# Sliding-window copy: a preliminary phase of overlapping loads, stores and direct copies on the scalar DMA queue, counted on one semaphore

A Trainium2 kernel in Tile, reviewed for correctness before it was run.

## The reference

~~~python
import numpy as np
def setup_inputs():
    batch, length, dim = (32, 4096, 256)
    window_size = 64
    stride = 32
    return {'x': np.random.randn(batch, length, dim).astype(np.float32), 'window_size': window_size, 'stride': stride}
def reference(x: np.ndarray, window_size: int, stride: int) -> np.ndarray:
    batch, length, dim = x.shape
    n_windows = (length - window_size) // stride + 1
    result = np.zeros((batch, n_windows, window_size, dim), dtype=np.float32)
    for i in range(n_windows):
        start = i * stride
        result[:, i] = x[:, start:start + window_size].copy()
    return result
import numpy as _np_drawn
_drawn = setup_inputs
def setup_inputs():
    _np_drawn.random.seed(210685406)
    return _drawn()
~~~

## The kernel before

This version passed the check below.

~~~python
from contextlib import ExitStack
import concourse.bass as bass
import concourse.tile as tile
from concourse import mybir
from concourse._compat import with_exitstack
DIRECT, IN, OUT = 32768, 16384, 16384
class Copier:
    def __init__(self, x, out, B, L, D, W, S, n_win):
        assert W == 2 * S and L % S == 0
        self.x, self.out = x, out
        self.B = B
        self.blk = S * D
        self.nb = L // S
        self.nw = n_win
    def xap(self, block, dims):
        return bass.AP(self.x.tensor, self.x.offset + block * self.blk, dims)
    def oap(self, half_window, dims):
        return bass.AP(self.out.tensor, self.out.offset + half_window * self.blk, dims)
    def windows(self, q, b, w0, n, half=None, piece=DIRECT):
        blk = self.blk
        row = [1, 2 * blk if half is None else blk]
        h = half or 0
        return q.dma_start(
            out=self.oap((b * self.nw + w0) * 2 + h, [[2 * blk, n], row]),
            in_=self.xap(b * self.nb + w0 + h, [[blk, n], row]),
            max_dma_last_dim=piece,
        )
    def load(self, q, t, b, c, rows):
        p, step, n, unit = rows
        return q.dma_start(
            out=t[p : p + (n - 1) * step + 1 : step, :],
            in_=self.xap(b * self.nb + c + p // unit, [[step // unit * self.blk, n], [1, self.blk]]),
            max_dma_last_dim=IN,
        )
    def store(self, q, t, b, c, rows, half):
        p, step, n, unit = rows
        w = b * self.nw + c + p // unit - half
        return q.dma_start(
            out=self.oap(2 * w + half, [[2 * step // unit * self.blk, n], [1, self.blk]]),
            in_=t[p : p + (n - 1) * step + 1 : step, :],
            max_dma_last_dim=OUT,
        )
class Staging:
    def __init__(self, c, tc, pool, dtype, items, bufs):
        self.c, self.items = c, items
        self.tiles = [pool.tile([128, c.blk], dtype, name=f"xb{i}") for i in range(bufs)]
        self.loaded = [tc.alloc_semaphore(f"loaded{i}") for i in range(bufs)]
        self.stored = [tc.alloc_semaphore(f"stored{i}") for i in range(bufs)]
        self.spilt = tc.alloc_semaphore("spilt")
        self.ended = tc.alloc_semaphore("ended")
        self.count = {sem: 0 for sem in (*self.loaded, *self.stored, self.spilt, self.ended)}
        self.after_load, self.after_store = {}, {}
    def issue(self, dma, sem):
        dma.then_inc(sem, 16)
        self.count[sem] += 16
    def load(self, q, g):
        i = g % len(self.tiles)
        b = self.items[g]
        if self.count[self.stored[i]]:
            q.wait_ge(self.stored[i], self.count[self.stored[i]])
        parts = [(k, 4, 32, 1) for k in range(4)] if g == 0 else [(0, 1, 128, 1)]
        for rows in parts:
            self.issue(self.c.load(q, self.tiles[i], b, 0, rows), self.loaded[i])
        self.after_load[g] = self.count[self.loaded[i]]
    def put(self, q, g, part, half, sem):
        k, n = part
        i = g % len(self.tiles)
        self.issue(self.c.store(q, self.tiles[i], self.items[g], 0, (k, n, 128 // n, 1), half), sem)
    def store(self, q, g):
        i = g % len(self.tiles)
        q.wait_ge(self.loaded[i], self.after_load[g])
        for half in (0, 1):
            n = 2 if (2 * g + half) % 4 < 2 else 1
            for k in range(n):
                self.put(q, g, (k, n), half, self.stored[i])
        self.after_store[g] = self.count[self.stored[i]]
    def store_pair(self, q, g):
        for k in (g, g + 1):
            q.wait_ge(self.loaded[k % len(self.tiles)], self.after_load[k])
        even, odd = (0, 2), (1, 2)
        for k, part, half in ((g, even, 1), (g, odd, 0), (g + 1, odd, 0), (g + 1, even, 1)):
            self.put(q, k, part, half, self.spilt)
        self.put(q, g, even, 0, self.ended)
        q.wait_ge(self.spilt, self.count[self.spilt])
        for k, part, half in ((g + 1, even, 0), (g, odd, 1), (g + 1, odd, 1)):
            self.put(q, k, part, half, self.ended)
    def wait_stored(self, q, g):
        if g in self.after_store:
            q.wait_ge(self.stored[g % len(self.tiles)], self.after_store[g])
        else:
            q.wait_ge(self.spilt, self.count[self.spilt])
    def run(self, q):
        bufs = len(self.tiles)
        for first in range(0, len(self.items), bufs):
            group = range(first, min(first + bufs, len(self.items)))
            for g in group:
                self.load(q, g)
            pair = group[-1] == len(self.items) - 1
            for g in group[:-2] if pair else group:
                self.store(q, g)
            if pair:
                self.store_pair(q, group[-2])
@with_exitstack
def kernel_body(
    ctx: ExitStack,
    tc: tile.TileContext,
    x: bass.AP,
    window_size: bass.AP,
    stride: bass.AP,
    out: bass.AP,
):
    nc = tc.nc
    W, S = int(window_size), int(stride)
    B, L, D = x.shape
    n_win = (L - W) // S + 1
    assert out.shape == (B, n_win, W, D)
    c = Copier(x, out, B, L, D, W, S, n_win)
    staged = [1, 4, 7, 10, 13, 16, 19, 22, 24, 26, B - 3, B - 2]
    place = {b: g for g, b in enumerate(staged)}
    direct = [b for b in range(B) if b not in staged]
    pool = ctx.enter_context(tc.tile_pool(name="xb", bufs=1))
    st = Staging(c, tc, pool, x.dtype, staged, 6)
    ring_d, ring_s, ring_r = nc.sync, nc.scalar, nc.gpsimd
    done = tc.alloc_semaphore("done")
    rest = tc.alloc_semaphore("rest")
    back = tc.alloc_semaphore("back")
    total = {done: 0, rest: 0, back: 0}
    def count(dma, sem):
        dma.then_inc(sem, 16)
        total[sem] += 16
    def blocks(part):
        for b, w, half in part:
            count(c.windows(ring_d, b, w, 16, half), done)
    def remainder(i, b, w, n, half=None, piece=DIRECT):
        count(c.windows(ring_r, b, w, n, half, piece), back if i == len(direct) - 4 and n == 15 else rest)
    first, last = 48, B - 1
    halves = [(b, w + (15 if w >= first else 0), half) for b in direct for w in range(0, 112, 16) for half in (0, 1)]
    spoilt = {(b + d, 0 if d > 0 else c.nw - 16, 0 if d > 0 else 1): g for b, g in place.items() for d in (1, -1) if b + d in direct}
    halves = [h for h in halves if h not in spoilt]
    spoilt = sorted(spoilt, key=spoilt.get)
    with tc.tile_critical():
        st.run(ring_s)
        pairs = iter([(first + d, half) for d in (0, 2) for half in (0, 1)])
        for i, b in enumerate(direct[:-1]):
            if i in (12, 15, 17, 18):
                w, half = next(pairs)
                remainder(i, last, w, 2, half, DIRECT // 2)
            if i == len(direct) - 2:
                remainder(i, last, first + 4, 11)
            remainder(i, b, first, 15, piece=DIRECT // 2 if i in (0, 1, 2, 7, 11, 15) else DIRECT)
        ring_r.drain()
        blocks(halves[:1])
        ring_d.wait_ge(back, 16)
        blocks(halves[1:])
        for h in spoilt:
            b = h[0] + (-1 if h[1] == 0 else 1)
            st.wait_stored(ring_d, place[b])
            blocks([h])
        total[st.ended] = st.count[st.ended]
        for sem, n in total.items():
            ring_d.wait_ge(sem, n)
_INS = ['x', 'window_size', 'stride']
_OUTS = [((32, 127, 64, 256), 'float32')]
_NUMBERS = {'window_size': 64, 'stride': 32}
def kernel(**inputs):
    import numpy as _np
    import concourse.bacc as _bacc
    import concourse.tile as _tile
    from concourse import mybir as _mybir
    from concourse.bass_utils import run_bass_kernel_spmd as _run
    nc = _bacc.Bacc("TRN2", target_bir_lowering=False, num_devices=1)
    arrays, args = {}, []
    for name in _INS:
        if name in _NUMBERS:
            args.append(_NUMBERS[name])
            continue
        a = _np.ascontiguousarray(inputs[name])
        if a.dtype.kind in "iu":
            a = a.astype(_np.int64)
        arrays[f"in_{name}_dram"] = a
        args.append(nc.dram_tensor(f"in_{name}_dram", a.shape, _mybir.dt.from_np(a.dtype), kind="ExternalInput").ap())
    for i, (shape, dtype) in enumerate(_OUTS):
        dt = _mybir.dt.from_np(_np.dtype(dtype))
        args.append(nc.dram_tensor(f"out_{i}_dram", shape, dt, kind="ExternalOutput").ap())
    with _tile.TileContext(nc) as tc:
        kernel_body(tc, *args)
    r = _run(nc, [arrays], core_ids=[0])
    got = tuple(r.results[0][f"out_{i}_dram"] for i in range(len(_OUTS)))
    return got[0]
~~~

## The change

Before the windowed copy begins, the scalar queue runs a series of transfers with different row counts: loads into the first staging tile, stores from it, and direct DRAM copies. Each, apart from the full 128-row reload, is followed by fifteen short strips of 1 to 15 rows over the first 512 columns of the same region. Every strip carries the same values as the transfer it overlaps, so the results are unchanged and the series exercises how transfers of different widths follow one another on one queue. The `seen` semaphore closes each group, and the other two queues wait for its total before the unchanged copy starts.

~~~diff
--- before.py
+++ after.py
@@ -137,9 +137,35 @@
     halves = [(b, w + (15 if w >= first else 0), half) for b in direct for w in range(0, 112, 16) for half in (0, 1)]
     spoilt = {(b + d, 0 if d > 0 else c.nw - 16, 0 if d > 0 else 1): g for b, g in place.items() for d in (1, -1) if b + d in direct}
     halves = [h for h in halves if h not in spoilt]
     spoilt = sorted(spoilt, key=spoilt.get)
+    seen = tc.alloc_semaphore("seen")
+    tests = 0
     with tc.tile_critical():
+        t, b = st.tiles[0], staged[0]
+        def strips(make):
+            for k in range(1, 16):
+                make(k).then_inc(seen, 16)
+        def settle(n):
+            nonlocal tests
+            tests += n
+            ring_s.wait_ge(seen, tests * 16)
+        for n in (128, 127, 120, 112):
+            c.load(ring_s, t, b, 0, (0, 1, n, 1)).then_inc(seen, 16)
+            strips(lambda k: ring_s.dma_start(out=t[:k, :512], in_=c.xap(b * c.nb, [[c.blk, k], [1, 512]])))
+            settle(16)
+        c.load(ring_s, t, b, 0, (0, 1, 128, 1)).then_inc(seen, 16)
+        settle(1)
+        for n in (112, 127, 126, 125, 120, 119, 104, 63, 31):
+            c.store(ring_s, t, b, 0, (0, 1, n, 1), 0).then_inc(seen, 16)
+            strips(lambda k: ring_s.dma_start(out=c.oap(2 * b * c.nw, [[2 * c.blk, k], [1, 512]]), in_=t[:k, :512]))
+            settle(16)
+        for n in (127, 31, 30, 15):
+            c.windows(ring_s, 0, 0, n, 0).then_inc(seen, 16)
+            strips(lambda k: ring_s.dma_start(out=c.oap(0, [[2 * c.blk, k], [1, 512]]), in_=c.xap(0, [[c.blk, k], [1, 512]])))
+            settle(16)
+        for q in (ring_d, ring_r):
+            q.wait_ge(seen, tests * 16)
         st.run(ring_s)
         pairs = iter([(first + d, half) for d in (0, 2) for half in (0, 1)])
         for i, b in enumerate(direct[:-1]):
             if i in (12, 15, 17, 18):
~~~

## The check

The check is the build for the chip, then a run in the instruction-level simulator with its race detector on. The run must end, and the outputs must be finite and agree with the reference within bounds. The ways it can end:

A. it passes
B. a data race: two accesses to the same memory (SBUF, PSUM or DRAM) that nothing orders, a PSUM bank conflict among them
C. a semaphore race: a wait that different increments can meet, or an increment or clear that is not ordered with a wait and can change what the wait sees
D. deadlock or hang: instructions wait on each other for ever, whether the build finds the cycle, the simulator stops, or the run times out
E. NaN or inf turns up in an output or on the way
F. wrong values: finite, but they differ from the reference by more than the check allows
G. a read of memory that was never written or still holds another tile's data, or an access out of bounds
H. the build refuses the kernel: no space, an operand or instruction that the hardware rules do not allow, or a check of the builder such as low-precision accumulation
I. the chip stops the program with an error

## The review, before the run

**Overlapping writes inside one group (highest risk).** In the first new loop, `c.load(ring_s, t, b, 0, (0, 1, n, 1))` writes `t[0:n, 0:8192]`. The next fifteen DMAs write `t[:k, :512]` for k = 1 to 15. No wait stands between the load and the strips, or between one strip and the next. The only wait is `settle(16)`, after all sixteen have been issued.

Row 0, columns 0 to 511, therefore has sixteen writers in flight. They share the issuing queue, `ring_s`, but no wait stands between them.

The Trainium skill's DMA page says that two DMAs on one queue, even on one SDMA engine, are not ordered in their writes; only the completion semaphore orders them. The same page makes the engine count the largest k up to 16 that divides the outer dims:
- A 128-row load spreads over 16 engines.
- A 127-row load uses one engine.
- A strip of 7 rows uses 7 engines.

The load and its strips therefore split the same rows differently. A given row can be written by one engine in the load and by another in the strip, so ring order does not cover the pair either.

The second loop repeats this in DRAM. `c.store(..., (0, 1, n, 1), 0)` writes half 0 of windows 0 to n-1 of batch 1. The strips write `c.oap(2 * b * c.nw, [[2 * c.blk, k], [1, 512]])`, which is the start of those same rows. The third loop does it at `c.oap(0, ...)` against `c.windows(ring_s, 0, 0, n, 0)`.

Equal values hide the overlap from a comparison with the reference, but a race detector looks at accesses and ordering.

The old code handles this case differently. `store_pair` rewrites spilt rows on the same queue and places `q.wait_ge(self.spilt, self.count[self.spilt])` between the two writes. `load` waits for `stored[i]` before it reuses a tile, also on the same queue. Nothing in the old version relies on queue order for an overlap.

**Semaphore `seen`.** The groups contribute 4·16 + 1 + 9·16 + 4·16 = 273 DMAs, so the total is 4368. Each `settle` asks for the full sum issued so far, so no partial set of completions can meet it. `done` already reaches 280·16 = 4480, so the size is not new. Counts are safe.

**Between groups.** Each group ends in a wait on the issuing queue, so group n+1 cannot overlap group n. The full 128-row reload has its own `settle(1)` before any store reads `t`. Safe.

**Hand-over to the old code.** `st.run(ring_s)` starts after the last `settle` on its own queue, so its reload of tile 0 is ordered after the reads and writes of the new phase. `ring_d` and `ring_r` wait for `tests * 16` before they write batch 0. Safe.

**Bounds and uninitialised reads.** The largest store is 127 rows from window 0 of batch 1, which stays inside that batch. The direct copies cover at most 127 windows of batch 0. The first load fills all 128 partitions. Safe.

**Values.** Each strip's source matches its destination row: block r of x for partition r, and the same block for half 0 of window r. The old path later rewrites every output row. Safe.

**Python scoping.** The lambdas run at once inside `strips`, so the later rebinding of `b` does no harm. `nonlocal tests` is legal in a nested function.

**Build and deadlock.** The shapes are plain two-dimensional fp32 patterns with contiguous rows, and no dtype is cast. All waits follow their increments in issue order on `ring_s`, which waits on nothing else in this phase.

**Least trusted place.** The first load of 128 rows followed by the strip `t[:1, :512]`, and then each strip against the next. This passes only if the detector treats one issuing queue as fully in order whatever the transfer shape.

Chances: A 19%, B 74%, C 3%, D 1%, E 0.5%, F 0.5%, G 0.5%, H 1%, I 0.5%.

Forecast: B

## The result

The version failed with a data race.

~~~text
RaceCondition: Single-core race (core 0)
WRITE(xb0_58) without proper synchronization with prior op WRITE(xb0_58) that updates seen to 16, but this WRITE only waited on seen >= 0. Both are SDMA packets (numbered per (queue, engine) ring, over the whole run, in the order their producers registered them): prior is packets on HWDGE queue of Activation (qActDynamicHW) engines 0,1,2,3,4,5,6,7,8,9,10,11,12,13,14,15 (#0 on engine 0); current is packets on HWDGE queue of Activation (qActDynamicHW) engines 0 (#1 on engine 0): same ring (engine 0), but no packet from #0 up to (not including) #1 carries DMB or WB, and a bit on the later packet  [cut]
Prior Instruction I-66 : ACT DMACopy out=[dt.float32@xb0_58_set:[[8192, 128], [4096, 2], [1, 4096]]] in=[dt.float32@in_x_dram_set+1048576:[[8192, 128], [4096, 2], [1, 4096]]] queue=qActDynamicHW mode=Copy oob_is_err=True cce_op=AluOpType.bypass single_packet=False ant_dge_precooked=True  update:S[seen]+=16
Current Instruction I-67 : ACT DMACopy out=[dt.float32@xb0_58_set:[[8192, 1], [1, 512]]] in=[dt.float32@in_x_dram_set+1048576:[[512, 1], [1, 512]]] queue=qActDynamicHW mode=Copy oob_is_err=True cce_op=AluOpType.bypass single_packet=False ant_dge_precooked=True  update:S[seen]+=16
~~~

## The repair

A later version passed the same check. Against the failing version:

~~~diff
--- before.py
+++ after.py
@@ -141,7 +141,9 @@
     seen = tc.alloc_semaphore("seen")
     tests = 0
     with tc.tile_critical():
-        t, b = st.tiles[0], staged[0]
+        t, u, b = st.tiles[0], st.tiles[1], staged[0]
+        def scrap(k):
+            return bass.AP(out.tensor, out.offset + 2 * staged[1] * c.nw * c.blk + 512 * k, [[2 * c.blk, k], [1, 512]])
         def strips(make):
             for k in range(1, 16):
                 make(k).then_inc(seen, 16)
@@ -151,17 +153,17 @@
             ring_s.wait_ge(seen, tests * 16)
         for n in (128, 127, 120, 112):
             c.load(ring_s, t, b, 0, (0, 1, n, 1)).then_inc(seen, 16)
-            strips(lambda k: ring_s.dma_start(out=t[:k, :512], in_=c.xap(b * c.nb, [[c.blk, k], [1, 512]])))
+            strips(lambda k: ring_s.dma_start(out=u[:k, 512 * k : 512 * k + 512], in_=c.xap(b * c.nb, [[c.blk, k], [1, 512]])))
             settle(16)
         c.load(ring_s, t, b, 0, (0, 1, 128, 1)).then_inc(seen, 16)
         settle(1)
         for n in (112, 127, 126, 125, 120, 119, 104, 63, 31):
             c.store(ring_s, t, b, 0, (0, 1, n, 1), 0).then_inc(seen, 16)
-            strips(lambda k: ring_s.dma_start(out=c.oap(2 * b * c.nw, [[2 * c.blk, k], [1, 512]]), in_=t[:k, :512]))
+            strips(lambda k: ring_s.dma_start(out=scrap(k), in_=t[:k, :512]))
             settle(16)
         for n in (127, 31, 30, 15):
             c.windows(ring_s, 0, 0, n, 0).then_inc(seen, 16)
-            strips(lambda k: ring_s.dma_start(out=c.oap(0, [[2 * c.blk, k], [1, 512]]), in_=c.xap(0, [[c.blk, k], [1, 512]])))
+            strips(lambda k: ring_s.dma_start(out=scrap(k), in_=c.xap(0, [[c.blk, k], [1, 512]])))
             settle(16)
         for q in (ring_d, ring_r):
             q.wait_ge(seen, tests * 16)
~~~

## Which parts matter

Each of these was run through the same check:

- only the part of the repair at lines 144 to 144 (from `t, b = st.tiles[0], staged[0]`) of the failing version: failed with a data race, as before
- the repair without its part at lines 154 to 154 (from `strips(lambda k: ring_s.dma_start(out=t[:k, :512], in_=c.xap(b * c.nb,`) of the failing version: failed with a data race, as before
- the repair without its part at lines 160 to 160 (from `strips(lambda k: ring_s.dma_start(out=c.oap(2 * b * c.nw, [[2 * c.blk,`) of the failing version: failed with a data race ("RaceCondition: Single-core race (core 0) / WRITE(out_0_dram) without proper synchronization with prior op WRITE(out_0_dram) that updates seen to 1056, but this WRITE only waited on seen >= 1040. Both are SDMA packets (numbered per (queue, engine) ring, over the whole run, in the order their producers registered them): prior is packets on HWDGE queue of Activation (qActDynamicHW) engines 0,1,2,3,4,5,6,7,8,9,10,11,12,13,14,15 (#65 on engine 0); current is packets on HWDGE queue of Activation (qActDynamicHW) engines 0 (#66 on engine 0): same ring (engine 0)")
- the repair without its part at lines 164 to 164 (from `strips(lambda k: ring_s.dma_start(out=c.oap(0, [[2 * c.blk, k], [1, 51`) of the failing version: failed with a data race ("RaceCondition: Single-core race (core 0) / WRITE(out_0_dram) without proper synchronization with prior op WRITE(out_0_dram) that updates seen to 3360, but this WRITE only waited on seen >= 3344. Both are SDMA packets (numbered per (queue, engine) ring, over the whole run, in the order their producers registered them): prior is packets on HWDGE queue of Activation (qActDynamicHW) engines 0 (#209 on engine 0); current is packets on HWDGE queue of Activation (qActDynamicHW) engines 0,1,2,3,4,5,6,7,8,9,10,11,12,13,14,15 (#210 on engine 0): the two DMAs spray")

## Why

The fault is that transfers with overlapping destinations were in flight together, with no completion wait between them. In the first new loop, `c.load(ring_s, t, b, 0, (0, 1, n, 1)).then_inc(seen, 16)` writes `t[0:n, 0:8192]`. The strips `out=t[:k, :512]` for k = 1 to 15 follow at once. The only wait, `settle(16)`, comes after all sixteen.

The message names the very first pair. The prior instruction is the 128-row load, with output `[[8192, 128], [4096, 2], [1, 4096]]`, spread over 16 engines as packet #0 on engine 0. The current one is the strip with k = 1, with output `[[8192, 1], [1, 512]]`, as packet #1 on engine 0. Both write row 0, columns 0 to 511. The load raises `seen` to 16 and the strip waited on `seen >= 0`, because nothing had been waited on yet. The two share a ring, yet the checker accepts no order there, since no packet from #0 up to #1 "carries DMB or WB".

The other two loops have the same fault, and the arithmetic of the part runs shows it:

- Four load groups of 16 DMAs plus the reload make 65 DMAs, so `settle(1)` waits on 65·16 = 1040. The 112-row store is the 66th and raises `seen` to 1056. The k = 1 strip behind it collides in `out_0_dram`, which is the message "updates seen to 1056, but this WRITE only waited on seen >= 1040".
- Nine store groups add 144 DMAs, giving 209 and 3344. The 127-window direct copy is the 210th, raising `seen` to 3360. It runs on engine 0 alone, since 127 has no divisor up to 16 other than 1. The packet reported next, #210, belongs to the k = 1 strip, which runs on 16 engines. The message then breaks off after "the two DMAs spray", so the rule it states there is not fully visible.

The repair gives every strip of a group destination bytes of its own. In the load loop, strips go to `u[:k, 512 * k : 512 * k + 512]` in the second tile. In the other two loops they go to `scrap(k)`, inside half 0 of the windows of batch `staged[1]`, which is 4. The column range for k runs from 512·k to 512·k + 511. The last, k = 15, ends at 8191, exactly the end of a row of `blk` = 32·256 = 8192. Within a group, no strip's destination meets another strip's or the bulk transfer's; later groups reuse these bytes after a `settle`.

This is a cure and not a silencing: no two writes in flight share a byte, and no wait was added or removed. `scrap` puts foreign values into batch 4, but the final `settle` completes before `st.run(ring_s)` reloads tile 1 and stores batch 4. The passing run agrees.

The part runs decide which lines matter. Each of the three replaced `strips(...)` lines is needed: leaving any one out brings back a race. The change at line 144 only defines `u` and `scrap`. Alone it fails as before, though the other three lines need its names. The semaphore `seen`, its counts and the closing waits of `ring_d` and `ring_r` were not at fault and are unchanged.

The evidence does not settle whether the strips against each other would also be reported, because the load-to-strip pair comes first. Keeping the overlapping targets and waiting on `seen` after every DMA should also give the order (not run).

## On a chip

Wrong output on a chip is unlikely here: each strip carries the values the bulk transfer writes, and tile 0 and the touched output rows are rewritten after a `settle`; this rests on the code. The missing order itself is real: the Trainium skill's DMA page says that sharing a queue or engine does not order the writes of two DMAs, so with differing values the result could be either one. No run on hardware is shown.

## The review in hindsight

The forecast was right, and the reported pair is the one the review trusted least: "The first load of 128 rows followed by the strip `t[:1, :512]`". The deciding step was to find that the only wait, `settle(16)`, follows all sixteen issues, and to apply the rule that one queue does not order writes. The contrast with `store_pair`, which waits on `spilt` before rewriting rows on the same queue, supported it.

It also refused to let equal values excuse the overlap. Its extension to the second and third loops was confirmed by the part runs at 1056 and 3360.

One emphasis was not needed for the first report. The review spent effort on the load and a strip landing a row on different engines, with a 7-row strip as the example, while the checker objected to two packets on the same ring of engine 0. The review's other argument, that even one SDMA engine does not order the writes, was the one that applied. The engine sets differ in all three reports (sixteen against one, sixteen against one, one against sixteen). The printed text argues from the shared ring of engine 0 in the first two, and in the third it turns to how the two DMAs spray before it breaks off.

## What to carry to other kernels

When a change issues several DMAs on one queue before a single wait, list the destination bytes of each and look for overlaps with the bytes the others write or read: the queue, and even a shared SDMA engine, does not order their writes, nor a later read after an earlier write. Equal values do not excuse the overlap to a race detector. Either give each transfer its own bytes or, before issuing the later one, wait for the earlier one's full completion count, and check that no other DMA in flight on that semaphore can help to meet the count, unless the wait asks for the full sum issued so far. Check each loop that repeats the pattern, since repairing one leaves the others racing.
